# A change to a kernel

A Trainium2 kernel in Tile for eight cores. Each change is traced through the code before it is run; then its result is given, and at the end why.

## The inputs

From the reference program:

~~~python
D_MODEL = 1024
BATCH = 1
SEQ = 1024
DEPTH = 2
CHUNK = 64
Q_BLOCK = 128
N_MIXERS = 2
EPS = 1e-6
A_HEADS = 8
A_LAT = 128
IDX_HEADS = 8
IDX_DIM = 64
TOPK_MAX = 256
A_Q_COLS = A_HEADS * A_LAT
A_IN_COLS = A_Q_COLS + A_LAT + IDX_HEADS * IDX_DIM + IDX_DIM + IDX_HEADS
B_HEADS = D_MODEL // 256
B_DK = D_MODEL // B_HEADS
B_DV = 2 * B_DK
B_IN_COLS = 2 * D_MODEL + 2 * (B_HEADS * B_DV)
ROPE_BASE = 10000.0
D_FF = 2816
CONV_W = 3
N_A = (DEPTH + N_MIXERS - 1) // N_MIXERS
N_B = DEPTH // N_MIXERS
kernel_name = 'hybrid_dsa_retention_convffn'
_drawn_inputs = setup_float32
def setup_float32(seed: int = 0) -> dict:
    key = jax.random.key(0)
    ks = jax.random.split(key, 16)
    def nrm(k, shape, scale):
        return jax.random.normal(k, shape, jnp.float32) * scale
    return {
        'x': nrm(ks[0], (BATCH, SEQ, D_MODEL), 1.0),
        'norm_mix_g': 1.0 + nrm(ks[1], (DEPTH, D_MODEL), 0.02),
        'norm_ffn_g': 1.0 + nrm(ks[2], (DEPTH, D_MODEL), 0.02),
        'a_w_in': nrm(ks[3], (N_A, D_MODEL, A_IN_COLS), D_MODEL ** -0.5),
        'a_q_g': 1.0 + nrm(ks[4], (N_A, A_LAT), 0.02),
        'a_k_g': 1.0 + nrm(ks[5], (N_A, A_LAT), 0.02),
        'a_iq_g': 1.0 + nrm(ks[6], (N_A, IDX_DIM), 0.02),
        'a_ik_g': 1.0 + nrm(ks[7], (N_A, IDX_DIM), 0.02),
        'a_w_out': nrm(ks[8], (N_A, A_Q_COLS, D_MODEL), A_Q_COLS ** -0.5),
        'b_w_in': nrm(ks[9], (N_B, D_MODEL, B_IN_COLS), D_MODEL ** -0.5),
        'b_out_g': 1.0 + nrm(ks[10], (N_B, B_HEADS * B_DV), 0.02),
        'b_w_out': nrm(ks[11], (N_B, B_HEADS * B_DV, D_MODEL), (B_HEADS * B_DV) ** -0.5),
        'f_w_up': nrm(ks[12], (DEPTH, D_MODEL, 2 * D_FF), D_MODEL ** -0.5),
        'f_conv_w': nrm(ks[13], (DEPTH, CONV_W, 2 * D_FF), CONV_W ** -0.5),
        'f_conv_b': nrm(ks[14], (DEPTH, 2 * D_FF), 0.01),
        'f_w_down': nrm(ks[15], (DEPTH, D_FF, D_MODEL), D_FF ** -0.5),
    }
def setup_float32(seed=0):
    import zlib
    import numpy as np
    out = dict(_drawn_inputs(seed))
    spreads = {}
    factors = {'a_q_g': 8.0,
     'a_k_g': 8.0,
     'a_iq_g': 3.569,
     'a_ik_g': 3.693,
     'b_out_g': 5.844,
     'f_conv_b': 4.841}
    for name, (base, spread) in spreads.items():
        noise = np.random.default_rng([zlib.crc32(name.encode()), seed]).standard_normal(out[name].shape)
        drawn = base * np.exp(spread * noise) if base else spread * noise
        out[name] = __import__('jax').numpy.asarray(drawn.astype(out[name].dtype))
    for name, factor in factors.items():
        out[name] = (out[name] * factor).astype(out[name].dtype)
    return out
def setup_inputs():
    return {k: jnp.asarray(v).astype(jnp.bfloat16) for k, v in setup_float32(0).items()}
~~~

## The kernel

This version passes the check below. Parts that the changes do not touch are left out, as marked.

~~~python
import numpy as np
import ml_dtypes
from concourse import mybir, bass
BF = mybir.dt.bfloat16
HF = mybir.dt.float16
F32 = mybir.dt.float32
ACT = mybir.ActivationFunctionType
OP = mybir.AluOpType
AX = mybir.AxisListType
ALL = [list(range(8))]
EIGHT = ("core_a", "core_b", "hbm")
FOUR = ("core_b", "hbm")
BIG = -1e30
D_FF = 2816
FC = 352
# ... lines 16 to 24 left out
def _tables():
# ... lines 26 to 32 left out
    rel = np.arange(512)[None, :] - np.arange(128)[:, None]
# ... lines 34 to 40 left out
def kernel(tc, ins, outs):
    nc = tc.nc
    out = outs[0]
    V, S, G, PE = nc.vector, nc.scalar, nc.gpsimd, nc.tensor
    pid = nc.partition_id()
    hid = pid % 4
    sid = pid // 4
# ... lines 48 to 57 left out
    def bcast(dst, src, pattern, rearr=False):
        with tc.collective(replica_groups=ALL, shared_outs=[dst], sems=1) as cc:
            (recv,) = cc.sems
            kw = dict(rearrange=pattern) if rearr else dict(repeat=pattern)
            inc = cc.remote_dma_broadcast_einops(dst, src, remote_sem=recv, **kw)
            cc.wait_inc(recv, inc, acquire=[dst])
# ... lines 64 to 70 stand in the diff
        smallc = keep.tile([128, 16], F32, name="smallc")
        neg05 = keep.tile([128, 8], F32, name="neg05")
        ones = keep.tile([128, 1], BF, name="ones")
        gmix = keep.tile([128, 2, 1024], BF, name="gmix")
# ... lines 75 to 83 stand in the diff
        ident, identh = cst2[:, 0, :], cst2[:, 1, :].bitcast(HF)
        iota8, pow3 = smallc[:, 0:8], smallc[:, 8:16]
# ... lines 86 to 92 stand in the diff
                self.xg = rot.tile([128, 1024], BF, name="nxg", tag="nxg", bufs=1)
                self.tot = None
            def cols(self, sl):
                junk = rot.tile([128, 512], BF, name="sqjunk", tag="sqjunk", bufs=1)
                ss = rot.tile([128, 1], F32, name="nss", tag="nss", bufs=2)
# ... lines 98 to 102 left out
                else:
                    V.tensor_tensor(tot[:], ss[:], self.tot[:], OP.add)
                self.tot = tot
            def share(self):
                ms = self.tot
                r = rot.tile([128, 1], F32, name="rstd", tag="rstd")
# ... lines 109 to 140 stand in the diff
            gsi = pa.tile([128, 2, 64], BF, name="gsi")
            junk = pa.tile([128, 1024], F32, name="junk")
            junk2 = pa.tile([128, 1024], BF, name="junk2")
            nc.sync.dma_start(out=xb[:], in_=ins["x"][0])
            V.memset(junk2[:], 0.0)
# ... lines 146 to 155 stand in the diff
            nc.gpsimd.dma_start(out=gsi[:, 1, :], in_=ins["a_ik_g"][0:1, :].partition_broadcast(128))
            nc.gpsimd.dma_start(out=smallc[:], in_=smalld[:])
            nc.sync.dma_start(out=maskb[:], in_=maskd[:, bass.ds((7 - pid) * 128, 1024)])
            S.activation(neg05[:, 0:1], neg05[:, 0:1], ACT.Sqrt)
            wt = one("warm0")
# ... lines 161 to 164 left out
            H = [slice(0, 512), slice(512, 1024)]
# ... lines 166 to 172 left out
            hT = pa.tile([128, 2, 8, 128], BF, name="hT")
            for i in range(2):
                tp = one("tph")[:].bitcast(BF).rearrange("p (a b) -> p a b", a=8)
# ... lines 176 to 181 left out
            epsx = pa.tile([128, 1], F32, name="epsx")
# ... lines 183 to 188 left out
            V.scalar_tensor_tensor(kg[:], gsm[:, 0, :], float(128 ** -0.5), gsm[:, 1, :], OP.mult, OP.mult)
            V.tensor_tensor(ig[:], gsi[:, 0, :], gsi[:, 1, :], OP.mult)
            sbank = lambda nm: ps.tile([128, 512], F32, name=nm, tag="S", bufs=6)
# ... lines 192 to 203 stand in the diff
                for k in range(8):
                    PE.matmul(pq[i][:], hT[:, hl, k, :], wq[i][:, k, :], start=(k == 0 and hl == 0), stop=(k == 7 and hl == 1))
            ss2 = pa.tile([128, 2], F32, name="ss2")
            jk = pa.tile([128, 192], BF, name="jk")
            S.activation(jk[:, 0:128], pck, ACT.Square, accum_out=ss2[:, 0:1], scale=float(128 ** -0.5))
# ... lines 209 to 223 left out
            kall = [pa.tile([128, 8, 256], BF, name=f"kall{i}") for i in range(2)]
# ... lines 225 to 227 left out
            CV = kall[1][:, :, 128:256]
            p8 = pidx.rearrange("p (a b) -> p a b", a=8)
# ... lines 230 to 233 left out
            tp = one("tpi")[:].bitcast(BF).rearrange("p (a b) -> p a b", a=8)
# ... lines 235 to 237 left out
            V.tensor_copy(qhlT[:, 4:8], tp[:, 4:8])
            V.scalar_tensor_tensor(k16[:], pck, ss2[:, 0:1], kg[:], OP.mult, OP.mult)
            S.mul(pay[1][:, 1, :], pck, rsx[:])
            tk2 = one("tk2")[:, 0:64].bitcast(HF)
            PE.transpose(tk2, k16[:], identh)
            V.tensor_copy(pay[1][:, 0, :].bitcast(HF), tk2)
            bcast(kall[1][:], pay[1][:].rearrange("p a b -> p (a b)"), AG)
            wi = pa.tile([128, 8], F32, name="wi")
            sqi = pa.tile([128, 8, 64], F32, name="sqi")
            rqi = pa.tile([128, 8], F32, name="rqi")
            S.activation(sqi[:], p8, ACT.Square, scale=0.125)
            V.tensor_reduce(rqi[:], sqi[:], AX.X, OP.add)
            S.activation(rqi[:], rqi[:], ACT.Sqrt, bias=epsx[:])
            V.reciprocal(rqi[:], rqi[:])
            V.tensor_scalar(wi[:], pki[:, 64:72], rsx[:], float(8 ** -0.5 * 64 ** -0.5), OP.mult, OP.mult)
            V.tensor_tensor(wi[:], wi[:], rqi[:], OP.mult)
            sj0 = pa.tile([128, 1], F32, name="sj0")
            S.activation(sj0[:], rqi[:, 0:1], ACT.Exp)
            V.tensor_copy(wq[0][0:1, 0, 0:1], pay[0][0:1, 0, 0:1])
# ... lines 257 to 290 stand in the diff
                    nc.sync.dma_start(out=wup[i][:, :, part * FC:(part + 1) * FC], in_=up[:, :, bass.ds(pid * FC + part * D_FF, FC)])
                dn = ins["f_w_down"][i]
                nc.sync.dma_start(out=wdn[i][:, 0:2, :], in_=dn[0:256, :].rearrange("(k p) c -> p k c", p=128))
# ... lines 294 to 297 left out
            crow = rot.tile([128, 704], BF, name="crow", bufs=1)
            V.memset(crow[:], 0.0)
            for part in range(2):
                for i in range(2):
                    sl = slice(part * FC, (part + 1) * FC)
                    nc.sync.dma_start(out=crow[4 * i:4 * i + 3, sl], in_=ins["f_conv_w"][i, :, bass.ds(pid * FC + part * D_FF, FC)])
                    nc.sync.dma_start(out=crow[4 * i + 3:4 * i + 4, sl], in_=ins["f_conv_b"][i:i + 1, bass.ds(pid * FC + part * D_FF, FC)])
            grow = rot.tile([4, 128], BF, name="grow", bufs=1)
# ... lines 306 to 339 stand in the diff
                last = r == ROUNDS - 1
                P0, N0 = c1_("P0"), c1_("N0")
                if last:
                    V.tensor_tensor(P0[:], lo[:], sr, OP.add)
# ... lines 344 to 347 left out
                V.tensor_scalar(u1[:], c1[:], 255.5, sr, OP.is_ge, OP.mult)
                V.tensor_scalar(u2[:], c2[:], 512.0, sr, OP.is_le, OP.mult)
                t1, t2n, lon = c1_("t1"), c1_("t2"), c1_("lo")
                if not last:
                    V.scalar_tensor_tensor(t2n[:], u1[:], N0[:], u2[:], OP.subtract, OP.add)
# ... lines 353 to 443 stand in the diff
                after_share()
            with tc.sbuf_pool(name="pf", bufs=2) as pf, tc.psum_pool(name="psu", bufs=8) as ps:
                bank = lambda nm: ps.tile([128, 512], F32, name=nm, tag="u")
                act = pf.tile([128, 3, 1024], BF, name="act", bufs=1)
# ... lines 448 to 460 stand in the diff
                    cw = convT[0:n, part * 3 + m, 4 * i:4 * i + 4]
                    tl = tail[0:n, part * 3 + m, :]
                    A = pf.tile([128, 512], F32, name="A", tag="A", bufs=6)
                    As[m, part, f] = A
                    S.activation(A[0:n, :], u[0:n, :], ACT.Identity, bias=cw[:, 3:4], scale=cw[:, 2:3])
                    if f == 0:
                        S.copy(tl, u[0:n, 510:512])
                    for tap in (1, 2):
                        w = cw[:, 2 - tap:3 - tap]
                        V.scalar_tensor_tensor(A[0:n, tap:512], u[0:n, 0:512 - tap], w, A[0:n, tap:512], OP.mult, OP.add)
                        if f:
                            V.scalar_tensor_tensor(A[0:n, 0:tap], tl[:, 2 - tap:2], w, A[0:n, 0:tap], OP.mult, OP.add)
                    if part == 0:
                        sl = pf.tile([128, 512], BF, name="sl", tag="sl")
# ... lines 475 to 488 stand in the diff
                    if 0 in ms:
                        pds[j, t] = bank("pd")
                    pd = pds[j, t][:, 0:c1 - c0]
                    for m in ms:
                        n = 128 if m < 2 else 96
# ... lines 494 to 509 stand in the diff
                    sl = slice(c0, c1)
                    if nxt:
                        V.tensor_tensor(xr[:, sl], xr[:, sl], px, OP.add)
                        nxt.cols(sl)
# ... lines 514 to 536 stand in the diff
                                store(j - 2)
                    if nxt:
# ... lines 539 to 547 left out
        wk = pbw.tile([128, 8, 256], BF, name="wk")
        wv = pbw.tile([128, 8, 512], BF, name="wv")
        wqb = pbw.tile([128, 8, 256], BF, name="wqb")
        wg = pbw.tile([128, 8, 512], BF, name="wg")
        cs = pbw.tile([128, 2, 512], F32, name="cs")
        dec = pbw.tile([128, 512], F32, name="dec")
# ... lines 554 to 560 stand in the diff
            nc.sync.dma_start(out=wv[:], in_=bw[:, :, bass.ds(2048 + hid * 512, 512)])
            nc.sync.dma_start(out=zet[:], in_=zetd[bass.ds(hid, 1)].squeeze(0))
            nc.sync.dma_start(out=wqb[:], in_=bw[:, :, bass.ds(hid * 256, 256)])
            nc.sync.dma_start(out=wg[:], in_=bw[:, :, bass.ds(4096 + hid * 512, 512)])
# ... lines 565 to 567 left out
        with tc.sbuf_pool(name="pb", bufs=1) as pb, tc.sbuf_pool(name="pb2", bufs=2) as pb2:
# ... lines 569 to 580 left out
            qT = pb.tile([128, 2, 512], BF, name="qTb")
# ... lines 582 to 584 left out
            stt = pb.tile([128, 2, 512], BF, name="stt")
            sta = pb.tile([128, 2, 512], BF, name="sta")
            gs = pb.tile([128, 4, 512], BF, name="gs")
            sT = pb.tile([128, 4, 512], BF, name="sT")
            y = pb.tile([128, 4, 512], BF, name="y")
# ... lines 590 to 608 stand in the diff
                    for d in range(2):
                        PE.transpose(tp[:, 128 * d:128 * d + 128], kT[:, d, t * 128:(t + 1) * 128], ident)
                    S.mul(kz[:, t, :], tp, zet[:, t:t + 1])
                for d in range(2):
                    p = bank("pst")
# ... lines 614 to 625 stand in the diff
                    p = bank("psc")
                    n = 512 - 128 * j
                    for d in range(2):
                        PE.matmul(p[:, 0:n], kT[:, d, j * 128:(j + 1) * 128], qT[:, d, j * 128:512], start=(d == 0), stop=(d == 1))
# ... lines 630 to 640 stand in the diff
                        PE.matmul(p[:, j * 128:512], vt[:, j, c * 128:(c + 1) * 128], sT[:, j, j * 128:512], start=(j == 0), stop=False)
                    for d in range(2):
# ... lines 643 to 649 stand in the diff
                    pos[j, t] = bank("pout")[:, 0:c1 - c0]
                    for c in range(4):
                        PE.matmul(pos[j, t], y[:, c, t * 128:(t + 1) * 128], bwout[:, c, c0:c1], start=(c == 0), stop=(c == 3))
# ... lines 653 to 655 left out
                for t in range(4):
                    for c in range(4):
                        PE.matmul(pss[:, t:t + 1], sq[:, c, t * 128:(t + 1) * 128], ones[:], start=(c == 0), stop=(c == 3))
# ... lines 659 to 676 stand in the diff
                            PE.matmul(px, ident, rv[:, bass.ds(sid * 4 + r, 1), :].squeeze(1), start=(r == 0), stop=(r == 3))
                        sl = slice(c0, c1)
                        V.tensor_tensor(xr[:, sl], xr[:, sl], px, OP.add)
# ... lines 680 to 682 stand in the diff
~~~

## The check

Each version is built for the chip and then run in the instruction-level simulator with its race detector on. The run must end, and the outputs must be finite and agree with the reference within bounds. A version can fail by a data race, a semaphore race, a deadlock, NaN or inf, wrong values, a read of memory that it has not written, or a refusal by the build. The simulator fills memory that was never written with NaN and refuses most reads of bytes that still belong to an earlier tile. Tile gives a tile its slot at its first write; tiles of one tag take their slots in the order in which the code first writes them, while other ready work may be reordered; a deadlock over slots is found when the kernel is built.

## Change 1, to the kernel above

~~~diff
--- before.py
+++ after.py
@@ -64,7 +64,15 @@
     AG = "R p f -> S p R f"
     A2A = "R p S f -> S p R f"
     SYNC = mybir.DependencyInfo(mybir.DependencyClass.Sync, mybir.DependencyReason.DATA)
-    with tc.manual_schedule(engines={mybir.EngineType.SP, mybir.EngineType.PE}), tc.sbuf_pool(name="keep", bufs=1) as keep, tc.sbuf_pool(name="rot", bufs=2) as rot:
+    ET = mybir.EngineType
+    few, most = {ET.SP, ET.PE}, {ET.SP, ET.PE, ET.Activation, ET.DVE}
+    order = [tc.manual_schedule(engines=few)]
+    order[0].__enter__()
+    def reorder(engines):
+        order[0].__exit__(None, None, None)
+        order[0] = tc.manual_schedule(engines=engines)
+        order[0].__enter__()
+    with tc.sbuf_pool(name="keep", bufs=1) as keep, tc.sbuf_pool(name="rot", bufs=2) as rot:
         xb = keep.tile([128, 1024], BF, name="xb")
         xr = keep.tile([128, 1024], F32, name="xr")
         cst2 = keep.tile([128, 2, 128], BF, name="cst2")
@@ -75,9 +83,17 @@
         gffn = keep.tile([128, 2, 1024], BF, name="gffn")
         convT = keep.tile([128, 6, 8], F32, name="convT")
         outgT = keep.tile([128, 4], F32, name="outgT")
-        ev = [keep.tile([128, 8, 4, 128], BF, name=f"ev{i}") for i in range(2)]
-        send = [keep.tile([128, 8, 512], BF, name=f"send{i}") for i in range(2)]
-        recvt = [keep.tile([128, 8, 512], BF, name=f"recvt{i}") for i in range(2)]
+        evt = keep.tile([128, 8192], BF, name="evt")
+        send = keep.tile([128, 8192], BF, name="send")
+        recvt = keep.tile([128, 8192], BF, name="recvt")
+        KP = [(0, 2), (2, 5), (5, 8)]
+        ev = [evt[:, 1024 * a:1024 * b].rearrange("p (r k t) -> p r k t", r=8, k=b - a) for a, b in KP]
+        def hcol(k, slots):
+            for p, (a, b) in enumerate(KP):
+                if k < b:
+                    return ev[p][:, slots, k - a, :]
+        def view(buf, c0, c1):
+            return buf[:, 8 * c0:8 * c1].rearrange("p (s c) -> p s c", s=8)
         wup = [keep.tile([128, 8, 704], BF, name=f"wup{i}") for i in range(2)]
         wdn = [keep.tile([128, 3, 1024], BF, name=f"wdn{i}") for i in range(2)]
         bwout = keep.tile([128, 4, 1024], BF, name="bwout")
@@ -86,7 +102,7 @@
         def keep_warm(ps, rhs, n):
             wt = ps.tile([128, 512], F32, name="warm", tag="warm", bufs=1)
             for _ in range(n):
-                PE.matmul(wt[:], rhs[:, 0:128], rhs, start=True, stop=True)
+                PE.matmul(wt[:, 0:256], rhs[:, 0:128], rhs, start=True, stop=True)
         class Norm:
             def __init__(self, gb):
                 self.gb = gb
@@ -109,32 +125,33 @@
                 G.tensor_tensor(r[:], ms[:, 0:1], neg05[:, 0:1], OP.pow)
                 hb = rot.tile([128, 1024], BF, name="hb", tag="hb", bufs=1)
                 mine = rot.tile([128, 8, 128], BF, name="mine", tag="mine", bufs=1)
-                with tc.psum_pool(name="psh", bufs=2) as ps:
-                    for f in range(2):
-                        V.tensor_scalar(hb[:, f * 512:f * 512 + 512], self.xg[:, f * 512:f * 512 + 512], r[:], None, OP.mult)
-                    for f in range(2):
+                with tc.psum_pool(name="psh", bufs=3) as ps:
+                    for a, b in KP:
+                        sl = slice(128 * a, 128 * b)
+                        V.tensor_scalar(hb[:, sl], self.xg[:, sl], r[:], None, OP.mult)
+                    for n, (a, b) in enumerate(KP):
                         tp = ps.tile([128, 4, 128], BF, name="tp", tag="tp")
-                        for k in range(4):
-                            c = (f * 4 + k) * 128
-                            PE.transpose(tp[:, k, :], hb[:, c:c + 128], ident)
-                        if f:
-                            S.copy(mine[:, 4:8, :], tp[:])
+                        for k in range(a, b):
+                            PE.transpose(tp[:, k - a, :], hb[:, 128 * k:128 * k + 128], ident)
+                        if n == 1:
+                            S.copy(mine[:, a:b, :], tp[:, 0:b - a])
                         else:
-                            V.tensor_copy(mine[:, 0:4, :], tp[:])
-                    keep_warm(ps, mine[:, 0:4, :].rearrange("p a b -> p (a b)"), 15)
-                with tc.collective(replica_groups=ALL, shared_outs=[ev[0][:], ev[1][:]], sems=2) as cc:
+                            V.tensor_copy(mine[:, a:b, :], tp[:, 0:b - a])
+                    keep_warm(ps, mine[:, 0:2, :].rearrange("p a b -> p (a b)"), 12)
+                with tc.collective(replica_groups=ALL, shared_outs=[e for e in ev], sems=3) as cc:
                     inc = []
-                    for f in range(2):
-                        inc.append(cc.remote_dma_broadcast_einops(ev[f][:].rearrange("p a b c -> p a (b c)"), mine[:, 4 * f:4 * f + 4, :].rearrange("p b c -> p (b c)"), remote_sem=cc.sems[f], repeat=AG))
-                    for f in range(2):
-                        cc.wait_inc(cc.sems[f], inc[f], acquire=[ev[f][:]])
+                    for n, (a, b) in enumerate(KP):
+                        inc.append(cc.remote_dma_broadcast_einops(ev[n].rearrange("p a b c -> p a (b c)"), mine[:, a:b, :].rearrange("p b c -> p (b c)"), remote_sem=cc.sems[n], repeat=AG))
+                    for n in range(3):
+                        cc.wait_inc(cc.sems[n], inc[n], acquire=[ev[n]])
         with tc.sbuf_pool(name="pa", bufs=1) as pa, tc.sbuf_pool(name="pa2", bufs=2) as pa2:
             ps_cm = tc.psum_pool(name="psa", bufs=1)
             ps = ps_cm.__enter__()
             one = lambda nm: ps.tile([128, 512], F32, name=nm, tag="t", bufs=2)
             aw = ins["a_w_in"][0].rearrange("(k p) c -> p k c", p=128)
-            widx = [pa.tile([128, 8, n], BF, name=f"widx{n}") for n in (128, 72, 512)]
-            wq, awout = send, recvt
+            widx = pa.tile([128, 8, 712], BF, name="widx")
+            wq = [send[:, 4096 * i:4096 * i + 4096].rearrange("p (k c) -> p k c", k=8) for i in range(2)]
+            awout = [recvt[:, 4096 * i:4096 * i + 4096].rearrange("p (k c) -> p k c", k=8) for i in range(2)]
             maskb = pa.tile([128, 1024], BF, name="maskb")
             mask2 = pa.tile([128, 1024], BF, name="mask2")
             gsm = pa.tile([128, 2, 128], BF, name="gsm")
@@ -146,10 +163,8 @@
             V.memset(neg05[:], 1.0)
             nc.scalar.dma_start(out=gmix[:, 0, :], in_=ins["norm_mix_g"][0:1, :].partition_broadcast(128))
             nc.sync.dma_start(out=cst2[:], in_=cst2d[:])
-            nc.sync.dma_start(out=widx[0][:], in_=aw[:, :, 1024:1152])
-            nc.sync.dma_start(out=widx[1][:], in_=aw[:, :, 1664:1736])
             for k in range(0, 8, 2):
-                nc.sync.dma_start(out=widx[2][:, k:k + 2, :], in_=aw[:, k:k + 2, 1152:1664])
+                nc.sync.dma_start(out=widx[:, k:k + 2, :], in_=aw[:, k:k + 2, 1024:1736])
             nc.gpsimd.dma_start(out=gsm[:, 0, :], in_=ins["a_q_g"][0:1, :].partition_broadcast(128))
             nc.gpsimd.dma_start(out=gsm[:, 1, :], in_=ins["a_k_g"][0:1, :].partition_broadcast(128))
             nc.gpsimd.dma_start(out=gsi[:, 0, :], in_=ins["a_iq_g"][0:1, :].partition_broadcast(128))
@@ -192,12 +207,12 @@
             pck, pidx, pki = sbank("pck")[:, 0:128], sbank("pidx")[:], sbank("pki")[:, 0:72]
             for i in range(2):
                 for k in range(8):
-                    PE.matmul(pki, hT[:, i, k, :], widx[1][:, k, :], start=(i == 0 and k == 0), stop=(i == 1 and k == 7))
-                    PE.matmul(pck, hT[:, i, k, :], widx[0][:, k, :], start=(i == 0 and k == 0), stop=(i == 1 and k == 7))
+                    PE.matmul(pki, hT[:, i, k, :], widx[:, k, 640:712], start=(i == 0 and k == 0), stop=(i == 1 and k == 7))
+                    PE.matmul(pck, hT[:, i, k, :], widx[:, k, 0:128], start=(i == 0 and k == 0), stop=(i == 1 and k == 7))
                     if i == 0:
-                        PE.matmul(pidx, hT[:, 0, k, :], widx[2][:, k, :], start=(k == 0), stop=False)
+                        PE.matmul(pidx, hT[:, 0, k, :], widx[:, k, 128:640], start=(k == 0), stop=False)
             for k in range(8):
-                PE.matmul(pidx, hT[:, 1, k, :], widx[2][:, k, :], start=False, stop=(k == 7))
+                PE.matmul(pidx, hT[:, 1, k, :], widx[:, k, 128:640], start=False, stop=(k == 7))
             pq = [sbank(f"pq{i}") for i in range(2)]
             qparts = [(i, hl) for i in range(2) for hl in range(2)]
             def qproj(i, hl):
@@ -257,34 +272,32 @@
             for k in range(0, 8, 2):
                 for i in range(2):
                     nc.sync.dma_start(out=wq[i][:, k:k + 2, :], in_=aw[:, k:k + 2, i * 512:i * 512 + 512])
+            reorder(most)
             acc = pa.tile([128, 1024], F32, name="acc")
+            accp = pa.tile([128, 1024], F32, name="accp")
+            V.tensor_scalar(mask2[:], maskb[:], -2.0, None, OP.mult)
+            POOL = (2, 4)
             for h in range(8):
-                rel = pa2.tile([128, 1024], F32, name="rel", tag="rel")
+                mine_ = h in POOL
+                rel = pa2.tile([128, 1024], F32, name="rel", tag="relp" if mine_ else "rel", bufs=1 if mine_ else 2)
                 for f in range(2):
                     sc = sbank("sc")
                     for i in range(2):
                         PE.matmul(sc[:], qhlT[:, h, :], KI[i][:, f * 4:f * 4 + 4, :], start=(i == 0), stop=(i == 1))
                     S.activation(rel[:, H[f]], sc[:], ACT.Relu)
-                V.scalar_tensor_tensor(acc[:], rel[:], wi[:, h:h + 1], maskb[:] if h == 0 else acc[:], OP.mult, OP.add)
+                if mine_:
+                    G.scalar_tensor_tensor(accp[:], rel[:], wi[:, h:h + 1], maskb[:] if h == POOL[0] else accp[:], OP.mult, OP.add)
+                elif h == 0:
+                    V.tensor_scalar(acc[:], rel[:], wi[:, h:h + 1], None, OP.mult)
+                else:
+                    V.scalar_tensor_tensor(acc[:], rel[:], wi[:, h:h + 1], acc[:], OP.mult, OP.add)
+                if h == 5:
+                    V.tensor_copy(awout[0][0:1, 0, 0:1], kall[1][0:1, 0, 0:1])
             for q in qparts:
                 qproj(*q)
-            rq = pa.tile([128, 8], F32, name="rq")
-            for h in range(8):
-                S.activation(junk2[:, 0:128], pq[h // 4][:, 128 * (h % 4):128 * (h % 4) + 128], ACT.Square, scale=float(128 ** -0.5), accum_out=rq[:, h:h + 1])
-            V.tensor_scalar(rq[:], rq[:], epsx[:], None, OP.add)
-            G.tensor_tensor(rq[:], rq[:], neg05[:], OP.pow)
-            q16 = pa.tile([128, 8, 128], HF, name="q16")
-            for h in range(8):
-                S.mul(q16[:, h, :], pq[h // 4][:, 128 * (h % 4):128 * (h % 4) + 128], rq[:, h:h + 1])
-            qT = pa.tile([128, 8, 128], HF, name="qT")
-            tp = one("tpq")[:].bitcast(HF).rearrange("p (a b) -> p a b", a=8)
-            for h in range(8):
-                PE.transpose(tp[:, h, :], q16[:, h, :], identh)
-            S.copy(qT[:], tp)
-            V.tensor_copy(awout[0][0:1, 0, 0:1], kall[1][0:1, 0, 0:1])
             aow = ins["a_w_out"][0].rearrange("(k p) c -> p k c", p=128)
             for f in range(2):
-                nc.sync.dma_start(out=awout[f][:], in_=aow[:, :, H[f]])
+                nc.sync.dma_start(out=awout[f], in_=aow[:, :, H[f]])
             def load_ffn(i):
                 up = ins["f_w_up"][i].rearrange("(k p) c -> p k c", p=128)
                 for part in range(2):
@@ -306,34 +319,41 @@
             nc.sync.dma_start(out=grow[:], in_=ins["b_out_g"][0].rearrange("(a b) -> a b", a=4))
             load_ffn(0)
             nc.sync.dma_start(out=bwout[:], in_=ins["b_w_out"][0].rearrange("(k p) c -> p k c", p=128))
-            tp = one("tpc")[:].bitcast(BF)[:, 0:768].rearrange("p (a b) -> p a b", a=6)
-            for part in range(2):
-                for m in range(3):
-                    n = 128 if m < 2 else 96
-                    o = part * FC + m * 128
-                    PE.transpose(tp[0:n, part * 3 + m, :], crow[:, o:o + n], ident)
-            for part in range(2):
-                V.tensor_copy(convT[:, part * 3:part * 3 + 2, :], tp[:, part * 3:part * 3 + 2, 0:8])
-                V.tensor_copy(convT[0:96, part * 3 + 2, :], tp[0:96, part * 3 + 2, 0:8])
-            tg = one("tg")[:].bitcast(BF)[:, 0:4]
-            PE.transpose(tg, grow[:], cst2[0:4, 0, 0:4])
-            V.tensor_copy(outgT[:], tg)
             load_ffn(1)
+            rq = pa.tile([128, 8], F32, name="rq")
+            q16 = pa.tile([128, 8, 128], HF, name="q16")
+            qT = pa.tile([128, 8, 128], HF, name="qT")
+            tq = one("tpq")[:].bitcast(HF).rearrange("p (a b) -> p a b", a=8)
+            def qcol(h):
+                return pq[h // 4][:, 128 * (h % 4):128 * (h % 4) + 128]
+            def qsq(h):
+                S.activation(junk2[:, 0:128], qcol(h), ACT.Square, scale=float(128 ** -0.5), accum_out=rq[:, h:h + 1])
+            def qrs():
+                V.tensor_scalar(rq[:], rq[:], epsx[:], None, OP.add)
+                G.tensor_tensor(rq[:], rq[:], neg05[:], OP.pow)
+            def qn(h):
+                S.mul(q16[:, h, :], qcol(h), rq[:, h:h + 1])
+                PE.transpose(tq[:, h, :], q16[:, h, :], identh)
+            def qe(f):
+                S.copy(qT[:, 4 * f:4 * f + 4], tq[:, 4 * f:4 * f + 4])
+            side = {0: [lambda h=h: qsq(h) for h in range(0, 4)], 1: [lambda h=h: qsq(h) for h in range(4, 8)],
+                    3: [lambda h=h: qn(h) for h in range(3)], 4: [lambda h=h: qn(h) for h in range(3, 6)],
+                    5: [lambda h=h: qn(h) for h in range(6, 8)], 6: [lambda: qe(0), lambda: qe(1)]}
             c1_ = lambda nm: pa2.tile([128, 1], F32, name=nm, tag=nm)
             mx, w = c1_("mx"), c1_("w")
             lo = c1_("lo")
-            V.tensor_scalar(mask2[:], maskb[:], -2.0, None, OP.mult)
-            V.tensor_tensor_reduce(junk[:], acc[:], mask2[:], -1.0, -3e38, OP.add, OP.max, lo[:])
-            V.tensor_reduce(mx[:], acc[:], AX.X, OP.max)
-            V.tensor_tensor(w[:], mx[:], lo[:], OP.add)
-            V.tensor_scalar(lo[:], lo[:], -1.0, None, OP.mult)
+            V.tensor_tensor_reduce(acc[:], acc[:], accp[:], 1.0, -3e38, OP.add, OP.max, mx[:])
+            V.tensor_tensor_reduce(junk[:], acc[:], mask2[:], 1.0, 3e38, OP.add, OP.min, lo[:])
+            V.tensor_tensor(w[:], mx[:], lo[:], OP.subtract)
             st = pa.tile([128, 8], F32, name="st")
             V.tensor_scalar(st[:], pow3, w[:], None, OP.mult)
             t1, t2 = c1_("t1"), c1_("t2")
+            V.scalar_tensor_tensor(t2[:], st[:, 0:1], 2.0, lo[:], OP.mult, OP.add)
             V.tensor_tensor(t1[:], lo[:], st[:, 0:1], OP.add)
-            V.scalar_tensor_tensor(t2[:], st[:, 0:1], 2.0, lo[:], OP.mult, OP.add)
             for r in range(ROUNDS):
                 c1, c2 = c1_("c1"), c1_("c2")
+                for fn in (side.get(r, []) if r == 0 else []):
+                    fn()
                 S.activation(junk2[:], acc[:], ACT.Sign, bias=t2[:], scale=-1.0, accum_out=c2[:])
                 V.tensor_scalar(junk[:], acc[:], t1[:], 0.0, OP.is_ge, OP.add, accum_out=c1[:])
                 sr, sn = st[:, r:r + 1], st[:, r + 1:r + 2]
@@ -353,91 +373,116 @@
                 V.scalar_tensor_tensor(t1[:], u1[:], P0[:], u2[:], OP.add, OP.add)
                 V.scalar_tensor_tensor(lon[:], u1[:], lo[:], u2[:], OP.add, OP.add)
                 lo, t2 = lon, t2n
+                for fn in (side.get(r, []) if r else []):
+                    fn()
+                if r == 1:
+                    qrs()
             hi, ch, mm = t1, c1_("ch"), c1_("mm")
             S.activation(junk2[:], acc[:], ACT.Sign, bias=hi[:], scale=-1.0, accum_out=ch[:])
             V.tensor_scalar(junk[:], acc[:], hi[:], BIG, OP.is_ge, OP.mult)
             V.tensor_tensor(junk[:], junk[:], acc[:], OP.add)
             v8 = pa.tile([128, 8], F32, name="v8")
+            s8 = pa.tile([128, 8], F32, name="s8")
             V.max(v8[:], junk[:])
             V.tensor_scalar(mm[:], ch[:], 0.5, -256.0, OP.mult, OP.add)
-            s8 = pa.tile([128, 8], F32, name="s8")
             V.tensor_scalar(s8[:], iota8, mm[:], 3e38, OP.is_gt, OP.mult)
-            V.tensor_tensor(s8[:], s8[:], v8[:], OP.add)
             thr = c1_("thr")
-            V.tensor_reduce(thr[:], s8[:], AX.X, OP.min)
+            s8b = pa.tile([128, 8], F32, name="s8b")
+            V.tensor_tensor_reduce(s8b[:], s8[:], v8[:], 1.0, 3e38, OP.add, OP.min, thr[:])
             V.tensor_tensor(thr[:], thr[:], lo[:], OP.max)
             bias = pa.tile([128, 1024], BF, name="bias")
             V.tensor_scalar(bias[:], acc[:], thr[:], BIG, OP.is_lt, OP.mult)
             ps_cm.__exit__(None, None, None)
-            psl_cm = tc.psum_pool(name="psl", bufs=3)
+            psl_cm = tc.psum_pool(name="psl", bufs=2)
             psl = psl_cm.__enter__()
             ps_cm = tc.psum_pool(name="pst", bufs=1)
             ps = ps_cm.__enter__()
+            b1 = lambda nm: ps.tile([128, 512], F32, name=nm, tag=nm)
             rsum = pa.tile([128, 8], F32, name="rsum")
             ob = pa.tile([128, 8, 128], BF, name="ob")
             oT = pa.tile([128, 8, 128], BF, name="oT")
-            V.tensor_copy(xr[:], xb[:])
-            lgs = {}
+            lgs, ms_, tps, pts, pos = {}, {}, {}, {}, {}
             def qk(h):
                 lgs[h] = psl.tile([128, 1024], F32, name="lg", tag="lg")
                 for f in range(2):
                     PE.matmul(lgs[h][:, H[f]], qT[:, h, :], KT[:, f * 4:f * 4 + 4, :], start=True, stop=True)
-            pts = {}
-            def soft(h):
+            def masked(h):
                 lm = pa2.tile([128, 1024], F32, name="lm", tag="rel")
                 nm = pa2.tile([128, 1], F32, name="nm", tag="nm")
-                V.tensor_tensor_reduce(lm[:], lgs[h][:], bias[:], 1.0, -3e38, OP.add, OP.max, nm[:])
-                V.tensor_scalar(nm[:], nm[:], -1.0, None, OP.mult)
+                V.tensor_tensor_reduce(lm[:], lgs[h][:], bias[:], -1.0, 3e38, OP.add, OP.min, nm[:])
                 p = pa2.tile([128, 1024], BF, name="p", tag="p")
-                S.activation(p[:], lm[:], ACT.Exp, bias=nm[:], accum_out=rsum[:, h:h + 1])
-                tp = one("tpp")[:].bitcast(BF).rearrange("p (a b) -> p a b", a=8)
+                S.activation(p[:], lm[:], ACT.Exp, bias=nm[:], scale=-1.0, accum_out=rsum[:, h:h + 1])
+                pts[h] = p
+            def flip(h):
+                tps[h] = b1("tpp")[:].bitcast(BF).rearrange("p (a b) -> p a b", a=8)
                 for k in range(8):
-                    PE.transpose(tp[:, k, :], p[:, k * 128:(k + 1) * 128], ident)
+                    PE.transpose(tps[h][:, k, :], pts[h][:, k * 128:(k + 1) * 128], ident)
+            def flipped(h):
                 pT = pa2.tile([128, 8, 128], BF, name="pT", tag="pT")
+                if h in (2, 5):
+                    S.copy(pT[:], tps[h])
+                else:
+                    V.tensor_copy(pT[:], tps[h])
                 pts[h] = pT
-                if h in (2, 5):
-                    S.copy(pT[:], tp)
-                else:
-                    V.tensor_copy(pT[:], tp)
             def pv(h):
-                po = one("po")[:, 0:128]
+                pos[h] = b1("po")[:, 0:128]
                 for k in range(8):
-                    PE.matmul(po, pts[h][:, k, :], CV[:, k, :], start=(k == 0), stop=(k == 7))
+                    PE.matmul(pos[h], pts[h][:, k, :], CV[:, k, :], start=(k == 0), stop=(k == 7))
+            def onorm(h):
                 ri = pa2.tile([128, 1], F32, name="ri", tag="ri")
                 V.reciprocal(ri[:], rsum[:, h:h + 1])
-                S.mul(ob[:, h, :], po, ri[:])
-            for h in range(3):
-                qk(h)
-            for h in range(8):
-                soft(h)
-                if h + 3 < 8:
-                    qk(h + 3)
-                if h:
+                S.mul(ob[:, h, :], pos[h], ri[:])
+            def oflip(h):
+                tps[h] = b1("tpo")[:].bitcast(BF)[:, 0:128]
+                PE.transpose(tps[h], ob[:, h, :], ident)
+                S.copy(oT[:, h, :], tps[h])
+            px0 = b1("px0")
+            def oproj(h):
+                PE.matmul(px0[:], oT[:, h, :], awout[0][:, h, :], start=(h == 0), stop=(h == 7))
+            qk(0)
+            qk(1)
+            for h in range(10):
+                if h < 8:
+                    masked(h)
+                if h + 2 < 8:
+                    qk(h + 2)
+                if 1 <= h <= 8:
+                    flipped(h - 1)
                     pv(h - 1)
-            pv(7)
-            sj = pa.tile([128, 1], F32, name="sj")
-            S.activation(sj[:], rsum[:, 7:8], ACT.Silu)
-            tp = one("tpo")[:].bitcast(BF).rearrange("p (a b) -> p a b", a=8)
-            for h in range(8):
-                PE.transpose(tp[:, h, :], ob[:, h, :], ident)
-            V.tensor_copy(oT[:, 0:4], tp[:, 0:4])
-            S.copy(oT[:, 4:8], tp[:, 4:8])
+                    onorm(h - 1)
+                if h < 8:
+                    flip(h)
+                if h == 8:
+                    sj = pa.tile([128, 1], F32, name="sj")
+                    S.activation(sj[:], rsum[:, 7:8], ACT.Silu)
+                if h >= 2:
+                    oflip(h - 2)
+                    oproj(h - 2)
+                if h == 0:
+                    V.tensor_copy(xr[:], xb[:])
+            tp = b1("tpo")[:].bitcast(BF)[:, 0:768].rearrange("p (a b) -> p a b", a=6)
+            for part in range(2):
+                for m in range(3):
+                    n = 128 if m < 2 else 96
+                    o = part * FC + m * 128
+                    PE.transpose(tp[0:n, part * 3 + m, :], crow[:, o:o + n], ident)
+            for part in range(2):
+                V.tensor_copy(convT[:, part * 3:part * 3 + 2, :], tp[:, part * 3:part * 3 + 2, 0:8])
+                V.tensor_copy(convT[0:96, part * 3 + 2, :], tp[0:96, part * 3 + 2, 0:8])
+            tg = b1("tpo")[:].bitcast(BF)[:, 0:4]
+            PE.transpose(tg, grow[:], cst2[0:4, 0, 0:4])
+            V.tensor_copy(outgT[:], tg)
             norm = Norm(gffn[:, 0, :])
-            for f in range(2):
-                px = one("px")
-                for k in range(8):
-                    PE.matmul(px[:], oT[:, k, :], awout[f][:, k, :], start=(k == 0), stop=(k == 7))
+            px1 = b1("tpp")
+            for k in range(8):
+                PE.matmul(px1[:], oT[:, k, :], awout[1][:, k, :], start=(k == 0), stop=(k == 7))
+            for f, px in enumerate((px0, px1)):
                 V.tensor_tensor(xr[:, H[f]], xr[:, H[f]], px[:], OP.add)
                 norm.cols(H[f])
+            reorder(few)
             ps_cm.__exit__(None, None, None)
             psl_cm.__exit__(None, None, None)
         H = [slice(0, 512), slice(512, 1024)]
-        sflat = [x[:].rearrange("p a b -> p (a b)") for x in send]
-        rflat = [x[:].rearrange("p a b -> p (a b)") for x in recvt]
-        eflat = [x[:].rearrange("p a b c -> p (a b c)") for x in ev]
-        def view(fl, c0, c1):
-            o = (c0 % 512) * 8
-            return fl[c0 // 512][:, o:o + 8 * (c1 - c0)].rearrange("p (s c) -> p s c", s=8)
         def ffn(i, norm, nxt, after_share=None):
             norm.share()
             if after_share:
@@ -448,13 +493,13 @@
                 us, As = {}, {}
                 order = [(m, part, f) for f in range(2) for m in range(3) for part in (1, 0)]
                 tail = pf.tile([128, 6, 2], F32, name="tail", bufs=1)
-                def up(m, part, f, kh):
+                def up(m, part, f, kp):
                     n = 128 if m < 2 else 96
-                    if kh == 0:
+                    if kp == 0:
                         us[m, part, f] = bank("u")
                     c = part * FC + m * 128
-                    for k in range(4 * kh, 4 * kh + 4):
-                        PE.matmul(us[m, part, f][0:n, :], wup[i][:, k, c:c + n], ev[kh][:, f * 4:f * 4 + 4, k % 4, :], start=(k == 0), stop=(k == 7))
+                    for k in range(*KP[kp]):
+                        PE.matmul(us[m, part, f][0:n, :], wup[i][:, k, c:c + n], hcol(k, slice(f * 4, f * 4 + 4)), start=(k == 0), stop=(k == 7))
                 def conv(m, part, f):
                     n = 128 if m < 2 else 96
                     u = us[m, part, f]
@@ -475,14 +520,15 @@
                         S.activation(sl[0:n, :], A[0:n, :], ACT.Silu)
                         eng = V if f and m else G
                         eng.tensor_tensor(act[0:n, m, 512 * f:512 * f + 512], sl[0:n, :], As[m, 1, f][0:n, :], OP.mult)
-                for o in order[:4]:
-                    up(*o, 0)
+                for kp in range(2):
+                    for o in order[:4]:
+                        up(*o, kp)
                 for n, o in enumerate(order):
-                    if n >= 4:
-                        up(*o, 0)
-                    up(*o, 1)
+                    for kp in range(0 if n >= 4 else 2, 3):
+                        up(*o, kp)
                     conv(*o)
-                pieces = [(0, 512), (512, 768), (768, 1024)] if nxt else [(256 * j, 256 * j + 256) for j in range(4)]
+                cuts = [0, 448, 832, 1024] if nxt else [0, 256, 512, 768, 896, 1024]
+                pieces = list(zip(cuts, cuts[1:]))
                 pds = {}
                 def dpart(j, t, ms):
                     c0, c1 = pieces[j]
@@ -494,16 +540,22 @@
                         PE.matmul(pd, act[0:n, m, t * 128:(t + 1) * 128], wdn[i][0:n, m, c0:c1], start=(m == 0), stop=(m == 2))
                     return pd
                 def down(j):
-                    sd = view(sflat, *pieces[j])
+                    sd = view(send, *pieces[j])
+                    if j == 0:
+                        for t in range(8):
+                            dpart(j, t, (0, 1, 2) if t < 4 else (0, 1))
                     for t in range(8):
-                        pd = dpart(j, t, (0, 1, 2))
+                        if j == 0:
+                            pd = dpart(j, t, (2,) if t >= 4 else ())
+                        else:
+                            pd = dpart(j, t, (0, 1, 2))
                         if t % 2:
                             S.copy(sd[:, t, :], pd)
                         else:
                             V.tensor_copy(sd[:, t, :], pd)
                 def collect(j):
                     c0, c1 = pieces[j]
-                    rv = view(rflat, *pieces[j])
+                    rv = view(recvt, *pieces[j])
                     px = bank("pxs")[:, 0:c1 - c0]
                     for r in range(8):
                         PE.matmul(px, ident, rv[:, r, :], start=(r == 0), stop=(r == 7))
@@ -514,23 +566,23 @@
                     else:
                         V.tensor_tensor(xb[:, sl], xr[:, sl], px, OP.add)
                 n = len(pieces)
-                with tc.collective(replica_groups=ALL, shared_outs=[recvt[0][:], recvt[1][:]] + ([] if nxt else [ev[0][:], ev[1][:]]), sems=n if nxt else 2 * n) as cc:
+                with tc.collective(replica_groups=ALL, shared_outs=[recvt[:]] + ([] if nxt else [evt[:]]), sems=n if nxt else 2 * n) as cc:
                     def exchange(j, dst, src, sem, pattern, rearr):
                         kw = {"rearrange" if rearr else "repeat": pattern}
                         return cc.remote_dma_broadcast_einops(dst, src, remote_sem=cc.sems[sem], **kw)
                     inc, inc2 = {}, {}
                     def land(j):
-                        cc.wait_inc(cc.sems[j], inc[j], acquire=[view(rflat, *pieces[j])])
+                        cc.wait_inc(cc.sems[j], inc[j], acquire=[view(recvt, *pieces[j])])
                         collect(j)
                         if not nxt:
-                            inc2[j] = exchange(j, view(eflat, *pieces[j]), xb[:, pieces[j][0]:pieces[j][1]], n + j, AG, False)
+                            inc2[j] = exchange(j, view(evt, *pieces[j]), xb[:, pieces[j][0]:pieces[j][1]], n + j, AG, False)
                     def store(j):
-                        cc.wait_inc(cc.sems[n + j], inc2[j], acquire=[view(eflat, *pieces[j])])
+                        cc.wait_inc(cc.sems[n + j], inc2[j], acquire=[view(evt, *pieces[j])])
                         c0, c1 = pieces[j]
-                        nc.sync.dma_start(out=out[0, :, c0:c1].rearrange("(r p) f -> p r f", p=128), in_=view(eflat, *pieces[j]))
+                        nc.sync.dma_start(out=out[0, :, c0:c1].rearrange("(r p) f -> p r f", p=128), in_=view(evt, *pieces[j]))
                     for j in range(n):
                         down(j)
-                        inc[j] = exchange(j, view(rflat, *pieces[j]), view(sflat, *pieces[j]), j, A2A, True)
+                        inc[j] = exchange(j, view(recvt, *pieces[j]), view(send, *pieces[j]), j, A2A, True)
                         if j >= 1 and not nxt:
                             land(j - 1)
                             if j >= 2:
@@ -554,7 +606,7 @@
         zet = pbw.tile([128, 4], F32, name="zet")
         xi = pbw.tile([128, 512], F32, name="xi")
         def load_b():
-            V.tensor_copy(wk[0:1, 0, 0:1], ev[1][0:1, 0, 0, 0:1])
+            V.tensor_copy(wk[0:1, 0, 0:1], evt[0:1, 8191:8192])
             bw = ins["b_w_in"][0].rearrange("(k p) c -> p k c", p=128)
             nc.sync.dma_start(out=wk[:], in_=bw[:, :, bass.ds(1024 + hid * 256, 256)])
             nc.sync.dma_start(out=cs[:], in_=csd[bass.ds(sid, 1)].squeeze(0))
@@ -590,19 +642,19 @@
             sq = pb.tile([128, 4, 512], BF, name="sqb")
             with tc.psum_pool(name="psr", bufs=8) as ps:
                 bank = lambda nm: ps.tile([128, 512], F32, name=nm, tag="pp")
-                def proj(p, w, c, kh):
-                    for k in range(4 * kh, 4 * kh + 4):
-                        PE.matmul(p[:], w[:, k, c * 128:(c + 1) * 128], ev[kh][:, bass.ds(sid * 4, 4), k % 4, :], start=(k == 0), stop=(k == 7))
+                def proj(p, w, c, kp):
+                    for k in range(*KP[kp]):
+                        PE.matmul(p[:], w[:, k, c * 128:(c + 1) * 128], hcol(k, bass.ds(sid * 4, 4)), start=(k == 0), stop=(k == 7))
                 pk = [bank("pk") for _ in range(4)]
-                for kh in range(2):
+                for kp in range(3):
                     for c in range(4):
-                        proj(pk[c], wk if c < 2 else wqb, c % 2, kh)
+                        proj(pk[c], wk if c < 2 else wqb, c % 2, kp)
                 rope(pk[0:2], kT)
                 rope(pk[2:4], qT)
                 for t in range(4):
                     p = bank("pv")
                     for k in range(8):
-                        PE.matmul(p[:], ev[k // 4][:, bass.ds(sid * 4 + t, 1), k % 4, :].squeeze(1), wv[:, k, :], start=(k == 0), stop=(k == 7))
+                        PE.matmul(p[:], hcol(k, bass.ds(sid * 4 + t, 1)).squeeze(1), wv[:, k, :], start=(k == 0), stop=(k == 7))
                     S.copy(vt[:, t, :], p[:])
                 for t in range(4):
                     tp = bank("tpk")[:, 0:128].bitcast(BF)
@@ -614,12 +666,12 @@
                     for t in range(4):
                         PE.matmul(p[:], kz[:, t, d * 128:(d + 1) * 128], vt[:, t, :], start=(t == 0), stop=(t == 3))
                     S.copy(stt[:, d, :], p[:])
-                with tc.collective(replica_groups=ALL, shared_outs=[recvt[0][:], recvt[1][:]], sems=2) as cc:
+                with tc.collective(replica_groups=ALL, shared_outs=[recvt[:]], sems=2) as cc:
                     inc = []
                     for f in range(2):
-                        inc.append(cc.remote_dma_broadcast_einops(recvt[f][:], stt[:, f, :], remote_sem=cc.sems[f], repeat=AG))
+                        inc.append(cc.remote_dma_broadcast_einops(view(recvt, 512 * f, 512 * f + 512), stt[:, f, :], remote_sem=cc.sems[f], repeat=AG))
                     for f in range(2):
-                        cc.wait_inc(cc.sems[f], inc[f], acquire=[recvt[f][:]])
+                        cc.wait_inc(cc.sems[f], inc[f], acquire=[view(recvt, 512 * f, 512 * f + 512)])
                 for d in range(2):
                     V.tensor_tensor(qs[:, d, :], qT[:, d, :], xi[:], OP.mult)
                 for j in range(4):
@@ -630,11 +682,11 @@
                     V.tensor_tensor(sT[:, j, j * 128:512], p[:, 0:n], dec[:, 0:n], OP.mult)
                 for c in range(4):
                     p = bank("pg")
-                    for kh in range(2):
-                        proj(p, wg, c, kh)
+                    for kp in range(3):
+                        proj(p, wg, c, kp)
                     S.activation(gs[:, c, :], p[:], ACT.Silu)
                 for f in range(2):
-                    V.tensor_copy(sta[:, f, :], recvt[f][:, bass.ds(hid, 1)].squeeze(1))
+                    V.tensor_copy(sta[:, f, :], view(recvt, 512 * f, 512 * f + 512)[:, bass.ds(hid, 1)].squeeze(1))
                 for c in range(4):
                     p = bank("pr")
                     for j in range(4):
@@ -643,7 +695,7 @@
                         PE.matmul(p[:], sta[:, d, c * 128:(c + 1) * 128], qs[:, d, :], start=False, stop=(d == 1))
                     S.activation(sq[:, c, :], p[:], ACT.Square)
                     V.scalar_tensor_tensor(y[:, c, :], p[:], outgT[:, c:c + 1], gs[:, c, :], OP.mult, OP.mult)
-                pieces = [(0, 512), (512, 768), (768, 1024)]
+                pieces = [(0, 448), (448, 832), (832, 1024)]
                 pos = {}
                 def oproj(j, t):
                     c0, c1 = pieces[j]
@@ -659,18 +711,18 @@
                 r4 = pb.tile([128, 4], F32, name="r4")
                 V.tensor_scalar(r4[:], pss, 1.0 / 512, EPS, OP.mult, OP.add)
                 G.tensor_tensor(r4[:], r4[:], neg05[:, 0:4], OP.pow)
-                with tc.collective(replica_groups=ALL, shared_outs=[recvt[0][:], recvt[1][:]], sems=3) as cc:
+                with tc.collective(replica_groups=ALL, shared_outs=[recvt[:]], sems=3) as cc:
                     inc = []
                     for j, cols in enumerate(pieces):
-                        sd = view(sflat, *cols)
+                        sd = view(send, *cols)
                         for t in range(4):
                             if j or t >= 2:
                                 oproj(j, t)
                             S.mul(sd[:, t, :], pos[j, t], r4[:, t:t + 1])
                             V.tensor_scalar(sd[:, 4 + t, :], pos[j, t], r4[:, t:t + 1], None, OP.mult)
-                        inc.append(cc.remote_dma_broadcast_einops(view(rflat, *cols), sd, remote_sem=cc.sems[j], rearrange=A2A))
+                        inc.append(cc.remote_dma_broadcast_einops(view(recvt, *cols), sd, remote_sem=cc.sems[j], rearrange=A2A))
                     for j, (c0, c1) in enumerate(pieces):
-                        rv = view(rflat, c0, c1)
+                        rv = view(recvt, c0, c1)
                         cc.wait_inc(cc.sems[j], inc[j], acquire=[rv])
                         px = bank("px")[:, 0:c1 - c0]
                         for r in range(4):
@@ -680,3 +732,4 @@
                         nf.cols(sl)
         ffn(1, nf, None)
         pbw_cm.__exit__(None, None, None)
+    order[0].__exit__(None, None, None)
~~~

### Trace

1. The hunks, in order.
   - `manual_schedule` is entered by hand; `reorder` swaps between `few` and `most`.
   - `ev`, `send` and `recvt` become three flat tiles of 8192 BF, with `KP`, `hcol` and `view`.
   - `keep_warm` writes 256 columns. `share` uses three chunks, `psh` bufs=3 and three semaphores.
   - `widx` is fused; `wq` and `awout` are views of `send` and `recvt`.
   - The indexer gains `accp` and tag `relp`, and heads 2 and 4 go to GpSimd.
   - Query normalisation moves into `side`. The bounds `lo` and `mx` are recomputed.
   - Attention is re-pipelined over tags `tpp`, `po`, `tpo`, `px0`, with `psl` bufs=2. The `crow`/`grow` transposes move after it.
   - The FFN gets new cuts and a split `down(0)`. Mixer B uses `hcol` and new pieces.

2. Layout. `evt[:, 1024*a:1024*b]` for KP gives 0:2048, 2048:5120 and 5120:8192. With r=8, k=b-a and t=128 these are 2048, 3072 and 3072 elements, exact and disjoint. `hcol`: k=1 gives p=0, index 1; k=2 gives p=1, index 0; k=4 gives p=1, index 2; k=7 gives p=2, index 2. The sender is `mine[:, a:b, :]`, f=(b-a)*128, against `p a (b c)`. All eight k are covered, each under its chunk's wait.

3. `share` in PSUM: `tp` is 4*128*2 = 1 KiB, one bank; three `tp` plus one `warm` is four banks. Chunk 1 copies `tp[:, 0:3]` to `mine[:, 2:5]`. The warm rhs is `mine[:, 0:2]`, 256 columns, written at n=0, and the output is 256 wide. Shapes agree.

4. Can both `wq` and `awout` live in flat tiles? `wq[1]` is `send[:, 4096:8192]`, 8x512. The DMA drops the `[:]` for `awout[f]`, an AP already. `awout` is first touched at h=5 by the copy from `kall[1]`; the loads follow. Later remote writes to `recvt` sit in a collective naming `recvt[:]` in shared_outs, entered after the `oproj` matmuls. `widx` columns 0:128, 128:640 and 640:712 equal source columns 1024:1152, 1152:1664 and 1664:1736. Correct slices.

5. Indexer. h=0 writes `acc` by `tensor_scalar` with no mask; h=1,3,5,6,7 accumulate. h=2 starts `accp` from `maskb` and h=4 adds. The sum holds all eight heads and the mask once. GpSimd touches `rel`, `wi`, `maskb` and `accp`, all SBUF, so its PSUM ban, in the Trainium skill's GPSIMD page, is not met. `relp` has one slot: head 4's Relu waits for head 2's GpSimd read, which waits on head 2's own Relu, `wi` and `maskb`. Nothing circular.

6. Bounds. Does the sign flip hold? The old call used scale -1 with max and then negated, meaningful only if the scale acts on the sum: -min(acc+mask2). The new one uses scale 1 and min, giving min directly. A masked column holds about -1e30+2e30, excluded by the min. `w = mx - lo` matches the old mx+(-min). `acc` as both output and first input is elementwise at the same addresses. `s8b` with min reproduces add followed by reduce.

7. `side`. r=0: squares 0..3. r=1: squares 4..7, then `qrs`. r=3,4,5: heads 0..2, 3..5, 6..7. r=6: both `qe`. Would `qT` be written? That needs ROUNDS of at least 7. The ROUNDS line is left out; `st` has eight columns and each round reads `r + 1`, which fits exactly seven rounds. Nothing printed contradicts it. The `pq` banks are written by `qproj` before round 0. `tq` takes one slot of tag `t` at head 0, with earlier `t` tiles already read.

8. Banks in attention: two `lg` tiles of 4 KiB take four banks; `tpp`, `po`, `tpo` and `px0` take four. Total eight. The earlier `psa` (2+6) is exited first.

9. Attention order, now fixed on ACT, DVE and PE.
   - h=0: masked(0), qk(2) into lg0's slot after DVE reads it, flip(0).
   - h=1: masked(1), qk(3), flipped(0) frees `tpp`, pv(0), onorm(0), flip(1).
   - h=2: masked(2), qk(4), flipped(1), pv(1) after onorm(0) has read `po`, onorm(1), flip(2), oflip(0), oproj(0).
   - h=8: flipped(7), pv(7), onorm(7), oflip(6). h=9: oflip(7), oproj(7) with stop.

   Could a slot wait point forward? Every last reader stands earlier in program order than the next writer of that tag, so no cycle forms. `tps[h-2]` is overwritten only after flipped(h-2). `pts[h]` is `p` at flip and `pT` at pv.

10. Softmax sign. `lm = -(logit+bias)` and min gives nm = -max. Exp with scale -1 and bias nm is exp(logit+bias-max). `px0` is a group in its own bank, so the `start` of other matmuls cannot clear its bits; the Trainium skill's PSUM page confines that clear to one bank. `px1` takes `tpp` after flipped(7).

11. Moved transposes: `tp` is 768 BF = 1536 bytes in `tpo`, then `tg` in the same tag after `convT` is copied. `convT` is first read in ffn's conv and `outgT` in mixer B. Both are written in time.

12. FFN. `up` with kp=0,1 for four units, then kp=2: k runs 0..7 with start at 0 and stop at 7. down(0): t=0..3 run m=0,1,2; t=4..7 run m=0,1, holding eight `u` banks. Could PE block? The `u` banks are freed by conv, which needs no pd. t=4..7 then add m=2 with no new bank, and `dpart(j, t, ())` only returns. Copies free banks before down(1). Width 448 is 1792 bytes, inside a bank.

13. Pieces and semaphores. `view` spans 8*c0:8*c1: 0:3584, 3584:6656, 6656:8192, disjoint. The last FFN has n=5, semaphores 0..4 and 5..9, sems=10. land(j-1) and store(j-2) use j and n+j, one semaphore each. The tail loops are left out. Mixer B's pieces match its buffers, and `view(recvt, 512*f, ...)` gives two 8x512 halves.

14. Space: growth in the first phase is `accp` 4096 + `relp` 4096 + `s8b`. The printed tiles of keep and rot come to about 116 KB, and those of pa plus pa2 to about 77 KB. That is near 194 KB against about 212,800 bytes, before the unprinted tiles.

15. Names: `ffn` assigns `order` as its own local, so `reorder`'s list survives to the final `__exit__`. In `load_b`, `evt[0:1, 8191:8192]` is 1x1 and lies in the third chunk, written by the broadcast.

16. Weighing: no fault follows from the printed lines. The riskiest new access is the read of `qT` in `qk(0)`, closed by `qe(0)`/`qe(1)` at r=6 as far as the eight columns of `st` show. Residual risk lies in the unseen ROUNDS, the hand-swapped schedule contexts and ten semaphores in one collective. The forecast is a pass.

Verdict before the run: it passes the check (chance of passing: 80 in 100).

### Result

The version was refused by the build.

~~~text
ValueError: I-369: Engine Pool is invalid for TensorScalarPtr instruction. Must be DVE. A scalar_tensor_tensor runs only on the Vector engine (DVE), and the compiler refuses the program. Use nc.vector.scalar_tensor_tensor
~~~

## Trying a fix

The message refuses a `TensorScalarPtr` instruction on engine Pool and names `scalar_tensor_tensor` as an operation of the Vector engine alone. One printed line puts it there: in the indexer loop, `h in POOL` with `POOL = (2, 4)` makes heads 2 and 4 call `G.scalar_tensor_tensor(accp[:], ...)`, where the kernel before the change used `V` for every head. Step 5 checked only that the operands lie in SBUF. A repair has to weight `rel` by `wi` and add it into `accp` without that instruction. Returning the two heads to `V` would undo the split. A scalar column in another Pool call may lower to the same instruction, so the weighting goes to `S.mul`, already used with column scales, and the sum to `G.tensor_tensor`, already used on Pool. No other printed `G.scalar_tensor_tensor` exists.

~~~diff
--- before.py
+++ after.py
@@ -287,5 +287,6 @@
                     S.activation(rel[:, H[f]], sc[:], ACT.Relu)
                 if mine_:
-                    G.scalar_tensor_tensor(accp[:], rel[:], wi[:, h:h + 1], maskb[:] if h == POOL[0] else accp[:], OP.mult, OP.add)
+                    S.mul(rel[:], rel[:], wi[:, h:h + 1])
+                    G.tensor_tensor(accp[:], rel[:], maskb[:] if h == POOL[0] else accp[:], OP.add)
                 elif h == 0:
                     V.tensor_scalar(acc[:], rel[:], wi[:, h:h + 1], None, OP.mult)
~~~

Pool now gets only a two-tensor add, with float32 and BF inputs mixed as the FFN product already does. The weight is applied after the Relu, so its sign is kept, and the mask still enters once. `S.mul` waits for `wi`, whose producers stand earlier, and no tile is added. The remaining risk is a second fault hidden by the build refusal: the hand-swapped schedules, slot order in attention, or the flat exchange buffers. Chance of passing: 72 in 100.

The patched version passed the check.

The run confirms that, with the Pool call split, the build accepts the patched version and its outputs agree with the reference; it was not run on a chip. The patch cures the fault for the check. The multiply leaves Pool for two extra `S.mul` in the Scalar engine's fixed order; the add stays on Pool. Weighting on `V` was another place. "Step 5 checked only" is too narrow: it also checked the sum and the `relp` slot.

## Why change 1 failed

The rule comes from the build and concerns the pair of instruction and engine: the fused `scalar_tensor_tensor` is accepted on Vector alone, wherever its operands lie. Before the change every head accumulated through `V.scalar_tensor_tensor`, which kept the lines legal. A Pool add of two tensors is a different instruction, and the run accepted it.

On a chip. The build refuses this version, so no program exists and nothing reaches a chip.

The trace in hindsight. Step 5 went wrong. It looked at the new Pool call, noted "all SBUF" and judged the call's legality by the PSUM ban alone. It took for granted that an operation legal on Vector is legal on Pool once its operands are in SBUF, and never asked about the engine's instruction set. In the printed kernel every earlier `scalar_tensor_tensor` is on `V`, the conv taps and `kg` among them, while `G` is given only `tensor_tensor` for compute. The new call was therefore the first of its kind in the printed lines. That pattern was a warning, not a proof; the rule itself is the build's.

Step 16 ranked the read of `qT` as the riskiest new access, although the Pool call was a new pairing of engine and instruction. Its statement that "no fault follows from the printed lines" was false, because the refused call is itself a printed line.

To carry over. When a change moves an elementwise operation from Vector to GpSimd, check that the instruction itself exists on Pool, besides where its operands lie; `scalar_tensor_tensor` is Vector only, while `tensor_tensor` built on Pool here.
